# A change to a kernel

A Trainium2 kernel in raw Bass. Each change is traced through the code before it is run; then its result is given, and at the end why.

## The inputs

From the reference program:

~~~python
D_MODEL = 1024
BATCH = 1
SEQ = 1024
DEPTH = 2
DEC_BATCH = 8
DEC_SEQ = 4
PAST_LEN = 8192
PAGE_SIZE = 128
N_EVEN = (DEPTH + 1) // 2
N_ODD = DEPTH // 2
MLA_HEADS = 8
MLA_NOPE = 64
MLA_ROPE = 32
MLA_V = 64
MLA_Q_LORA = 384
MLA_KV_LORA = 256
MLA_WIDTH = MLA_HEADS * MLA_V
MLA_SCALE = (MLA_NOPE + MLA_ROPE) ** -0.5
ROPE_THETA = 10000.0
S5_GROUPS = 32
S5_GROUP_CH = 16
S5_STATE = 64
S5_WIDTH = S5_GROUPS * S5_GROUP_CH
NSA_HEADS = 16
NSA_KV_GROUPS = 2
NSA_REP = NSA_HEADS // NSA_KV_GROUPS
NSA_HEAD_DIM = 64
NSA_WIDTH = NSA_HEADS * NSA_HEAD_DIM
NSA_KV_WIDTH = NSA_KV_GROUPS * NSA_HEAD_DIM
NSA_BLOCK = 64
NSA_TOPK = 16
NSA_WINDOW = 512
NSA_QCHUNK = 64
NSA_SCALE = NSA_HEAD_DIM ** -0.5
FORCED_BONUS = float(NSA_REP + 1)
Q_BLOCK = 128
EPS = 1e-6
EVEN_SIZES = (MLA_Q_LORA, MLA_KV_LORA, MLA_ROPE, MLA_WIDTH, S5_WIDTH, S5_WIDTH)
EVEN_IN = sum(EVEN_SIZES)
ODD_SIZES = (NSA_WIDTH,) + (NSA_KV_WIDTH,) * 6 + (3 * NSA_HEADS, NSA_WIDTH)
ODD_IN = sum(ODD_SIZES)
~~~

The reference program's inputs, by name, type and shape:

~~~text
x_prompt: float32 [1, 1024, 1024]
x_sample: float32 [8, 4, 1024]
cache_mla: float32 [1, 640, 128, 288]
state_s5: float32 [1, 8, 32, 64, 2]
cache_nsa_kv: float32 [1, 640, 128, 4, 2, 64]
state_nsa_win: float32 [1, 8, 512, 2, 2, 64]
page_table: int32 [8, 64]
norm_even: float32 [1, 1024]
w_in_even: float32 [1, 1024, 2208]
mla_g_q: float32 [1, 384]
mla_g_kv: float32 [1, 256]
mla_w_uq: float32 [1, 384, 8, 96]
mla_w_uk: float32 [1, 256, 8, 64]
mla_w_uv: float32 [1, 256, 8, 64]
s5_lambda_re: float32 [1, 32, 64]
s5_lambda_im: float32 [1, 32, 64]
s5_log_dt: float32 [1, 32]
s5_b_re: float32 [1, 32, 64, 16]
s5_b_im: float32 [1, 32, 64, 16]
s5_c_re: float32 [1, 32, 16, 64]
s5_c_im: float32 [1, 32, 16, 64]
s5_d: float32 [1, 32, 16]
s5_w_glu: float32 [1, 512, 512]
s5_b_glu: float32 [1, 512]
w_out_even: float32 [1, 1024, 1024]
norm_odd: float32 [1, 1024]
w_in_odd: float32 [1, 1024, 2864]
nsa_pe_k: float32 [1, 64, 64]
nsa_pe_v: float32 [1, 64, 64]
nsa_phi1_k: float32 [1, 4096, 64]
nsa_phi2_k: float32 [1, 64, 64]
nsa_phi1_v: float32 [1, 4096, 64]
nsa_phi2_v: float32 [1, 64, 64]
w_out_odd: float32 [1, 1024, 1024]
norm_final: float32 [1024]
~~~

## The kernel

This version passes the check below. Parts that the changes do not touch are left out, as marked.

~~~python
from contextlib import ExitStack
import numpy as np
import concourse.bass as bass
import concourse.mybir as mybir
F32 = mybir.dt.float32
I32 = mybir.dt.int32
ALU = mybir.AluOpType
ACT = mybir.ActivationFunctionType
AX = mybir.AxisListType.X
ds = bass.ds
P = 128
D_MODEL, SEQ, DB, DT = 1024, 1024, 8, 4
NS = DB * DT
NTOK = SEQ + NS
NTILE = SEQ // P
KD = D_MODEL // P
PAST, PAGE = 8192, 128
NPAGE = PAST // PAGE
POOL = (DB * NPAGE * 5 + 3) // 4
EPS = 1e-6
NEG = -1e30
MH, NOPE, ROPE, MV = 8, 64, 32, 64
QL, KVL = 384, 256
ROW = KVL + ROPE
# ... lines 25 to 33 left out
NH, NG, HD = 16, 2, 64
# ... lines 35 to 37 left out
KVW = NG * HD
# ... lines 39 to 41 left out
BLK, WIN = 64, 512
# ... lines 43 to 50 left out
def next_iteration(nc, sems):
    for s in sems:
        nc.gpsimd.sem_clear(s)
    nc.all_engine_barrier()
# ... lines 55 to 70 left out
class TilePrep:
    def __init__(self, nc, c, S, x, h, hT, st, g):
        self.nc, self.c, self.S, self.x, self.h, self.hT, self.st, self.g = nc, c, S, x, h, hT, st, g
# ... lines 74 to 76 left out
        nc, S, st = self.nc, self.S, self.st
# ... lines 78 to 82 left out
        nc, S, st = self.nc, self.S, self.st
# ... lines 84 to 89 left out
    def turn(self, pe, n):
        nc, S = self.nc, self.S
        pe.wait_ge(S["rs"], 2)
        for k in range(KD):
            t = nc.tensor.transpose(self.c["bank"][:, k // 4, (k % 4) * n:(k % 4 + 1) * n], self.h[:n, k * P:(k + 1) * P], self.c["ident"][:n, :n])
        t.then_inc(S["T"], 1)
    def turned(self, dve, n):
        nc, S = self.nc, self.S
        dve.wait_ge(S["T"], 1)
        for b in range(2):
            nc.vector.tensor_tensor(self.hT[:, 4 * b:4 * b + 4, :n], self.c["bank"][:, b, :4 * n].rearrange("p (k t) -> p k t", k=4),
                                    self.g[:, 4 * b:4 * b + 4].unsqueeze(2).broadcast_to((P, 4, n)), ALU.mult).then_inc(S["hT"], 1)
    def alone(self, n, src):
        nc, S = self.nc, self.S
# ... lines 104 to 122 left out
        def sb(name, shape):
            return ctx.enter_context(nc.sbuf_tensor(name, shape, F32))
# ... lines 125 to 133 left out
        rows = sb("ev_rows", [P, ROW])
# ... lines 135 to 140 left out
        S = {n: cleared(nc, ctx, "ev_s_" + n) for n in names}
        bank = c["bank"]
# ... lines 143 to 200 left out
                        t = nc.tensor.transpose(bank[:, 7, k * n:(k + 1) * n], cqn[:n, k * P:(k + 1) * P], c["ident"][:n, :n])
                    pe.wait_ge(S["rows"], 1)
                    for k in range(2):
                        t = nc.tensor.transpose(bank[:, 2, k * n:(k + 1) * n], rows[:n, k * P:(k + 1) * P], c["ident"][:n, :n])
                    t = nc.tensor.transpose(bank[:QD, 2, 2 * n:3 * n], rows[:n, ROW - QD:ROW], c["ident"][:n, :n])
# ... lines 206 to 253 left out
def attention(nc, c, block, S, buf, units, qT, kdim):
    bank = c["bank"]
# ... lines 256 to 258 left out
    def width(u):
        return units[u]["nblk"] * P
# ... lines 261 to 266 left out
    def _(pe):
        def scores(u):
            unit = units[u]
# ... lines 270 to 274 left out
            for lo in range(0, w, 512):
                hi = min(w, lo + 512)
                t = nc.tensor.matmul(scores_ps(u)[:, lo:hi], qT[:kdim, unit["q0"]:unit["q0"] + P], unit["kT"][:, lo:hi], start=True, stop=True)
            t.then_inc(S["sc"], 1)
        def values(u):
            unit = units[u]
            pe.wait_ge(S["exp"], u + 1)
            if u >= 1:
                pe.wait_ge(S["pT"], u)
            for b in range(unit["nblk"]):
                t = nc.tensor.transpose(pT_ps[:, b * P:(b + 1) * P], p[:, u % 2, b * P:(b + 1) * P], c["ident"][:])
            t.then_inc(S["tr"], 1)
        def weighted(u):
            unit = units[u]
# ... lines 289 to 296 stand in the diff
        scores(0)
        for u in range(n):
            if ("pe", u) in side:
                side["pe", u](pe)
            if u + 1 < n:
                scores(u + 1)
            values(u)
# ... lines 304 to 307 left out
    def _(act):
        for u in range(n):
            act.wait_ge(S["mx"], u + 1)
            if u >= 2:
                act.wait_ge(S["tr"], u - 1)
                act.wait_ge(S["rd"], u - 1)
            nc.scalar.activation(p[:, u % 2, :width(u)], scores_ps(u)[:, :width(u)], ACT.Exp, bias=nmax[:, u % 2:u % 2 + 1],
# ... lines 315 to 318 left out
    def _(dve):
        link = Chain(dve, S["dv"])
        def maximum(u):
            dve.wait_ge(S["sc"], u + 1)
            for lo, m in units[u]["masks"]:
                link(nc.vector.tensor_tensor(scores_ps(u)[:, lo:lo + P], scores_ps(u)[:, lo:lo + P], m, ALU.add))
            nc.vector.tensor_reduce(nmax[:, u % 2:u % 2 + 1], scores_ps(u)[:, :width(u)], AX, ALU.max, negate=True).then_inc(S["mx"], 1)
        def turned(u):
# ... lines 327 to 330 left out
            dve.wait_ge(S["tr"], u + 1)
            if u >= 2:
                dve.wait_ge(S["pv"], u - 1)
            nc.vector.tensor_copy(pT[:, u % 2, :width(u)], pT_ps[:, :width(u)]).then_inc(S["pT"], 1)
        def out(u):
            dve.wait_ge(S["pv"], u + 1)
# ... lines 337 to 351 left out
def mla_prompt(nc, a, d, c, act_t):
    cqT, ckvT, krT, oa, qlat, qrope = (act_t[k] for k in ("cqT", "ckvT", "krT", "oa", "qlat", "qrope"))
    bank = c["bank"]
    with ExitStack() as ctx:
        ctx.callback(nc.all_engine_barrier)
        def sb(name, shape):
            return ctx.enter_context(nc.sbuf_tensor(name, shape, F32))
# ... lines 359 to 369 left out
        S = {n: cleared(nc, ctx, "mp_s_" + n) for n in ["tab", "w", "pre", "ev"] + ATT_SEMS}
        half = ROPE // 2
# ... lines 372 to 377 left out
        with nc.Fori(0, MH) as h:
            with nc.Block() as block:
# ... lines 380 to 387 left out
                parts = ((0, 512), (512, 512), (SEQ, NS))
# ... lines 389 to 400 left out
                        t = nc.tensor.transpose(bank[:NOPE, 7, k * P:(k + 1) * P], wk[:, k, :], c["ident"][:])
# ... lines 402 to 411 left out
                def dve_before(dve, link):
                    for j, (t0, n) in enumerate(parts):
# ... lines 414 to 419 left out
                        nc.vector.tensor_tensor(qT[NOPE:QD, t0:t0 + n], rt[NOPE:QD, 0, :n], rt[NOPE:QD, 1, :n], ALU.add).then_inc(S["ev"], 1)
                        dve.wait_ge(S["ev"], j + 1)
                    dve.wait_ge(S["pre"], 4)
                    nc.vector.tensor_copy(v[:].rearrange("p i e -> p (i e)"), bank[:, 6, :]).then_inc(S["ev"], 1)
                    nc.vector.tensor_copy(wkT[:].rearrange("p k e -> p (k e)"), bank[:NOPE, 7, 0:2 * P]).then_inc(S["ev"], 1)
# ... lines 425 to 439 left out
class Ring:
# ... lines 441 to 445 left out
        for _, by in order:
# ... lines 447 to 449 left out
    def fill(self, pe, S, name):
# ... lines 451 to 453 left out
        if n >= 4:
            by, count = self.emptied[n - 4]
            pe.wait_ge(S["ev" + by], count)
        return n % 4
    def full(self, eng, S, name):
        n = self.place[name]
        eng.wait_ge(S["tr"], n + 1)
        return n % 4
    def wait_emptied(self, eng, S, name):
        by, count = self.emptied[self.place[name]]
        eng.wait_ge(S["ev" + by], count)
def mla_sample(nc, a, d, c, act_t):
    ckvT, krT, oa, qlat, qrope = (act_t[k] for k in ("ckvT", "krT", "oa", "qlat", "qrope"))
    bank = c["bank"]
    NQ = MH * DT
    GP = 4
    NG4 = NPAGE // GP
    NSG = 4
    NPR = NG4 // 2
    with ExitStack() as ctx:
        ctx.callback(nc.all_engine_barrier)
        def sb(name, shape):
            return ctx.enter_context(nc.sbuf_tensor(name, shape, F32))
        pg = sb("ms_pg", [P, NPAGE, ROW])
# ... lines 478 to 488 left out
        nm = sb("ms_nm", [P, NSG])
        nmn = sb("ms_nmn", [NQ, 1])
        gd = sb("ms_gd", [P, NSG])
        gdn = sb("ms_gdn", [NQ, 1])
        nmt = sb("ms_nmt", [P, NSG])
        gdt = sb("ms_gdt", [P, NSG])
        cm = sb("ms_cm", [P, 1])
        row = sb("ms_row", [1, NQ])
        row4 = sb("ms_row4", [1, NSG, NQ])
        nM = sb("ms_nM", [P, 1])
        one = sb("ms_one", [1, 1])
        w = sb("ms_w2", [P, NSG])
        wd = sb("ms_wd", [P, NSG])
        oc = sb("ms_oc", [P, KVL + 1])
        rd = sb("ms_rd", [NQ, 1])
        ol = sb("ms_ol", [NQ, KVL])
        olT = sb("ms_olT", [P, 2, MH, DB, DT])
        sel = sb("ms_sel", [P, NQ])
        s_w = cleared(nc, ctx, "ms_s_w")
# ... lines 508 to 524 stand in the diff
                nc.vector.memset(qr[:NOPE], 0.0).then_inc(S["done"], 1)
                nc.vector.memset(knew[:NOPE], 0.0).then_inc(S["done"], 1)
                nc.vector.memset(one[:], 1.0).then_inc(S["done"], 1)
                dve.wait_ge(S["done"], 3)
        next_iteration(nc, S.values())
        def fills(main, tail):
            order = []
# ... lines 532 to 552 left out
            order.append((("pT", NSG - 1), "A"))
            return Ring(order)
        def o_ps(sg):
            return bank[:, 6 + sg // 2, (sg % 2) * KVL:(sg % 2 + 1) * KVL]
        def run(b, main, tail, following):
            ring = fills(main, tail)
            with nc.Block() as block:
                @block.sync
# ... lines 561 to 572 stand in the diff
                        pe.wait_ge(s_group[g], 16 * GP)
                        for k in range(2):
                            f = ring.fill(pe, S, (f"k{k}", g))
                            for j in range(GP):
                                t = nc.tensor.transpose(bank[:, f, j * P:(j + 1) * P], pg[:, GP * g + j, k * P:(k + 1) * P], c["ident"][:])
                            t.then_inc(S["tr"], 1)
                        f = ring.fill(pe, S, ("r", g))
                        for j in range(GP):
                            t = nc.tensor.transpose(bank[:QD, f, j * P:(j + 1) * P], pg[:, GP * g + j, ROW - QD:ROW], c["ident"][:])
                        t.then_inc(S["tr"], 1)
# ... lines 583 to 597 left out
                    def new_scores():
# ... lines 599 to 602 left out
                        nc.tensor.matmul(o, qr[:QD, :], knew[:QD, :], start=False, stop=True).then_inc(S["tr"], 1)
                    def new_turn():
                        pe.wait_ge(S["en"], 1)
                        f = ring.fill(pe, S, "pnT")
                        nc.tensor.transpose(bank[:DT, f, 0:NQ], sn[:], c["ident"][:NQ, :NQ]).then_inc(S["tr"], 1)
                    def turn_probs(sg):
# ... lines 609 to 611 left out
                            t = nc.tensor.transpose(bank[:, f, j * P:(j + 1) * P], p[:, sg % 2, j * P:(j + 1) * P], c["ident"][:])
                        t.then_inc(S["tr"], 1)
                    def values(sg):
                        ring.wait_emptied(pe, S, ("pT", sg))
                        if sg == 0:
                            if tail:
                                pe.wait_ge(S["oc"], 1)
                            pe.wait_ge(S["new"], 16)
                            ring.wait_emptied(pe, S, "pnT")
                            nc.tensor.matmul(o_ps(0)[:NQ], pnT[:], new[:, 0:KVL], start=True, stop=False)
                        for j in range(GP):
                            for g in range(4):
                                t = nc.tensor.matmul(o_ps(sg)[g * NQ:(g + 1) * NQ], pT[:, sg % 2, j * P + g * NQ:j * P + (g + 1) * NQ], pg[:, 16 * sg + GP * g + j, 0:KVL],
                                                     start=j == 0 and not (sg == 0 and g == 0), stop=j == GP - 1)
                        t.then_inc(S["pv"], 1)
                    def tail_row():
                        f = ring.fill(pe, S, "row")
                        nc.tensor.transpose(bank[:1, f, 0:P], cm[:], c["ident"][:]).then_inc(S["tr"], 1)
                    def tail_spread():
                        pe.wait_ge(S["wx"], 1)
                        f = ring.fill(pe, S, "nM")
                        nc.tensor.matmul(bank[:, f, 0:1], row4[:].rearrange("p j r -> p (j r)"), one[:], start=True, stop=True).then_inc(S["tr"], 1)
                    def tail_sum():
                        pe.wait_ge(S["oc"], 1)
                        f = ring.fill(pe, S, "osum")
                        nc.tensor.matmul(bank[:NQ, f, 0:KVL + 1], sel[:], oc[:], start=True, stop=True).then_inc(S["tr"], 1)
                    def tail_turn():
# ... lines 639 to 641 left out
                            t = nc.tensor.transpose(bank[:, f, k * NQ:(k + 1) * NQ], ol[:, k * P:(k + 1) * P], c["ident"][:NQ, :NQ])
                        t.then_inc(S["tr"], 1)
# ... lines 644 to 716 left out
                def _(dve):
# ... lines 718 to 801 left out
                        if pi == 2:
                            new_probs()
                        if pi % 2:
                            maximum(pi // 2)
                    dve.wait_ge(S["exp"], NSG)
                    dve.wait_ge(S["en"], 1)
                    V.tensor_copy(nmt[:], nm[:])
                    link(V.tensor_copy(gdt[:], gd[:]))
                    V.tensor_tensor(gdt[:NQ, 0:1], gdt[:NQ, 0:1], gdn[:], ALU.add)
                    link(V.tensor_reduce(cm[:], nm[:], AX, ALU.min))
            next_iteration(nc, S.values())
        run(0, True, False, True)
        with nc.Fori(1, DB - 1) as b:
            run(b, True, True, True)
        run(DB - 1, True, True, False)
        run(DB, False, True, False)
        wv = [pg[:, 2 * k:2 * k + 2, :].rearrange("p j r -> p (j r)")[:, 0:MW] for k in range(2)]
        with nc.Block() as block:
            @block.sync
            def _(sp):
                for k in range(2):
                    sp.dma_start(wv[k], a["mla_w_uv"][0, k * P:(k + 1) * P].rearrange("p h e -> p (h e)")).then_inc(s_w, 16)
            @block.tensor
            def _(pe):
# ... lines 826 to 830 left out
                t.then_inc(S["pv"], 1)
            @block.vector
            def _(dve):
                dve.wait_ge(S["pv"], 1)
                nc.vector.tensor_copy(oa[:NS, NTILE, :], bank[:NS, 0, :]).then_inc(S["done"], 1)
                dve.wait_ge(S["done"], 1)
def s5_matrices(nc, a, d, c, m):
    bank = c["bank"]
    with ExitStack() as ctx:
        ctx.callback(nc.all_engine_barrier)
        def sb(name, shape):
            return ctx.enter_context(nc.sbuf_tensor(name, shape, F32))
# ... lines 843 to 870 left out
        s_zero = cleared(nc, ctx, "sm_s_zero")
# ... lines 872 to 877 left out
        with nc.Block() as block:
            @block.sync
            def _(sp):
# ... lines 881 to 892 left out
                sp.wait_ge(s_zero, 1)
# ... lines 894 to 897 left out
            def _(pool):
                nc.gpsimd.memset(toep[:], 0.0).then_inc(s_zero, 1)
# ... lines 900 to 914 left out
                        t = nc.tensor.transpose(bank[:, 0, (2 * i + hf) * P:(2 * i + hf + 1) * P], c_in[:, i, hf, :], c["ident"][:])
# ... lines 916 to 919 left out
                        t = nc.tensor.transpose(bank[:, 4 * i + k // 4, (k % 4) * P:(k % 4 + 1) * P], xb[:, i, k].rearrange("p j q -> p (j q)"), c["ident"][:])
# ... lines 921 to 933 left out
            def _(dve):
# ... lines 935 to 945 left out
                turn = 6.283185307179586
# ... lines 947 to 1012 left out
    bank = c["bank"]
# ... lines 1014 to 1018 left out
        def sb(name, shape):
            return ctx.enter_context(nc.sbuf_tensor(name, shape, F32))
# ... lines 1021 to 1030 left out
        S = {n: cleared(nc, ctx, "sp_s_" + n) for n in names}
        for hf in range(2):
# ... lines 1033 to 1117 left out
    bank = c["bank"]
# ... lines 1119 to 1122 left out
        def sb(name, shape):
            return ctx.enter_context(nc.sbuf_tensor(name, shape, F32))
# ... lines 1125 to 1133 left out
        S = {n: cleared(nc, ctx, "ss_s_" + n) for n in names}
# ... lines 1135 to 1151 left out
                    x = nc.tensor.transpose(bank[:, 0, i * P:(i + 1) * P], st_in[:, :, i], c["ident"][:])
# ... lines 1153 to 1166 left out
                    nc.tensor.transpose(bank[:, 4, i * P:(i + 1) * P], hl[:, i].rearrange("p b k -> p (b k)"), c["ident"][:])
                    x = nc.tensor.transpose(bank[:NPAIR, 5, i * P:(i + 1) * P], hlast[:, i, :], c["ident"][:])
# ... lines 1169 to 1195 left out
def even_output(nc, a, d, c, act_t):
    zaT, zbT, oa = act_t["zaT"], act_t["zbT"], act_t["oa"]
    bank = c["bank"]
    with ExitStack() as ctx:
        ctx.callback(nc.all_engine_barrier)
        def sb(name, shape):
            return ctx.enter_context(nc.sbuf_tensor(name, shape, F32))
        gT = sb("eo_g", [P, 4, 512])
        sg = sb("eo_sg", [P, 2, 512])
# ... lines 1205 to 1214 left out
        S = {n: cleared(nc, ctx, "eo_s_" + n) for n in names}
# ... lines 1216 to 1261 left out
        def iteration(after=None, now=None, before=None):
            with nc.Block() as block:
# ... lines 1264 to 1284 left out
                                t = nc.tensor.transpose(bank[:, 0, k * n:(k + 1) * n], sg[:n, 0, k * P:(k + 1) * P], c["ident"][:n, :n])
# ... lines 1286 to 1295 left out
                def _(dve):
                    if now:
# ... lines 1298 to 1301 left out
                        for hf in range(2):
                            dve.wait_ge(S["o"], hf + 1)
                            cols = slice(hf * 512, (hf + 1) * 512)
# ... lines 1305 to 1313 left out
        iteration(after=prompt(0))
        iteration(after=prompt(1), now=prompt(0))
        with nc.Fori(1, NTILE - 1) as i:
            iteration(after=(P, (i + 1) * P, i + 1), now=prompt(i), before=(P, (i - 1) * P, i - 1))
        iteration(after=sample, now=prompt(NTILE - 1), before=prompt(NTILE - 2))
        iteration(now=sample, before=prompt(NTILE - 1))
        iteration(before=sample)
def odd_projection(nc, a, d, c, o):
    kv, ksT, kwT, gate, kTs = (o[k] for k in ("kv", "ksT", "kwT", "gate", "kTs"))
    bank = c["bank"]
    chunks = ((0, 512), (512, 6 * KVW + 3 * NH), (6 * KVW + 3 * NH, 6 * KVW + 3 * NH + 512), (6 * KVW + 3 * NH + 512, ODD_TOK))
    with ExitStack() as ctx:
        ctx.callback(nc.all_engine_barrier)
        def sb(name, shape):
            return ctx.enter_context(nc.sbuf_tensor(name, shape, F32))
# ... lines 1329 to 1339 left out
        S = {n: cleared(nc, ctx, "op_s_" + n) for n in names}
        s_rows = cleared(nc, ctx, "op_s_rows")
        s_zero = cleared(nc, ctx, "op_s_zero")
        with nc.Block() as block:
# ... lines 1344 to 1348 left out
            def _(sp):
# ... lines 1350 to 1353 left out
                for gg in range(NG):
                    sp.dma_start(ksT[HD:HD + 1, gg, :], a["c_kpos"]).then_inc(s_w, 16)
                    sp.dma_start(kwT[HD:HD + 1, gg, :], a["c_kpos"]).then_inc(s_w, 16)
                sp.wait_ge(s_w, 16 * (KD + 5))
        prep = TilePrep(nc, c, S, x, h, hT, st, g)
        def tile(n, tok0, i, prompt, following=None):
            with nc.Block() as block:
                @block.sync
                def _(sp):
                    if prompt:
                        prep.load(sp, P, following(sp))
                    else:
                        sp.dma_start(a["o_nsa_rows_prompt"][0, 0].rearrange("(i p) k g d -> p i (k g d)", p=P), kv[:, :, 0:512]).then_inc(s_rows, 16)
                        sp.dma_start(a["o_nsa_win_prompt"][0, 0].rearrange("(i p) k g d -> p i (k g d)", p=P), kv[:, NTILE - WIN // P:, 512:768]).then_inc(s_rows, 16)
# ... lines 1368 to 1372 left out
                    if not prompt:
# ... lines 1374 to 1377 left out
                        sp.wait_ge(s_rows, 16 * (DB + 3))
                @block.gpsimd
                def _(pool):
                    if prompt:
                        pool.wait_ge(S["tk"], 2)
                        nc.gpsimd.tensor_copy(kv[:, ds(i, 1), :].rearrange("p i c -> p (i c)"), tk[:]).then_inc(S["kv"], 1)
                @block.scalar
                def _(act):
# ... lines 1386 to 1390 left out
                    for j in range(2):
                        act.wait_ge(S["tok"], 3 + j)
                        nc.scalar.activation(zs[:n, 512 * j:512 * (j + 1)], bank[:n, 4 + j, :], ACT.Silu).then_inc(S["z"], 1)
                @block.tensor
                def _(pe):
# ... lines 1396 to 1407 left out
                    if prompt:
                        for j in range(4):
                            lo = (2 * KVW if j < 2 else 4 * KVW) + (j % 2) * HD
                            t = nc.tensor.transpose(bank[:HD, 2, j * n:(j + 1) * n], tk[:n, lo:lo + HD], c["ident"][:n, :n])
                    else:
                        for j in range(2):
                            t = nc.tensor.transpose(bank[:, 2, j * n:(j + 1) * n], tk[:n, (2 + 2 * j) * KVW:(3 + 2 * j) * KVW], c["ident"][:n, :n])
# ... lines 1415 to 1435 left out
        prep.alone(P, d["x1"][0:P, :])
        with nc.Fori(0, NTILE) as i:
            tile(P, i * P, i, True, lambda sp: d["x1"][ds(sp.snap((i + 1) % NTILE) * P, P), :])
            next_iteration(nc, S.values())
        prep.alone(NS, d["x1"][SEQ:NTOK, :])
        tile(NS, SEQ, NTILE, False)
def compress(nc, a, d, c, o):
# ... lines 1443 to 1448 stand in the diff
            return ctx.enter_context(nc.sbuf_tensor(name, shape, F32))
# ... lines 1450 to 1477 stand in the diff
            def _(pool):
                nc.gpsimd.memset(phi[BLK:, :, :, 0:HD], 0.0).then_inc(s_zero, 1)
            def load_weights(eng, half):
                rows = slice(half * BLK, (half + 1) * BLK)
                for kind, (p1, p2, pe) in enumerate((("nsa_phi1_k", "nsa_phi2_k", "nsa_pe_k"), ("nsa_phi1_v", "nsa_phi2_v", "nsa_pe_v"))):
                    eng.dma_start(phi[rows, kind, :, half * HD:(half + 1) * HD], a[p1][0].rearrange("(r x) m -> r x m", x=HD)).then_inc(s_w, 16)
                    eng.dma_start(phi2[rows, kind, :], a[p2][0]).then_inc(s_w, 16)
                    eng.dma_start(pe_sb[rows, kind, :], a[pe][0]).then_inc(s_w, 16)
# ... lines 1486 to 1518 stand in the diff
                    t = nc.tensor.transpose(bank[:2 * NTILE, 6, gg * HD:(gg + 1) * HD], vT[:, gg, :], c["ident"][:HD, :HD])
                t.then_inc(S["out"], 1)
# ... lines 1521 to 1533 stand in the diff
        with nc.Fori(0, DB) as b:
# ... lines 1535 to 1582 stand in the diff
            next_iteration(nc, [*S.values(), *s_half[1]])
        with nc.Block() as block:
            @block.sync
            def _(sp):
                for queue in range(2):
                    sp.wait_ge(s_half[0][queue], 16 * QP)
def nsa_prompt(nc, a, d, c, o):
    kv, ksT, kwT, gate, kcp, vcp, oall = (o[k] for k in ("kv", "ksT", "kwT", "gate", "kcp", "vcp", "oall"))
    bank = c["bank"]
    NC = 2 * NTILE
    with ExitStack() as ctx:
        ctx.callback(nc.all_engine_barrier)
        def sb(name, shape):
            return ctx.enter_context(nc.sbuf_tensor(name, shape, F32))
        qT = sb("np_q", [P, SEQ])
        gh = sb("np_gh", [P, 3, NTILE])
        cmask = sb("np_cmask", [P, NTILE, NC])
        sc = sb("np_sc", [P, NTILE, NC])
# ... lines 1601 to 1607 left out
        s_zero = cleared(nc, ctx, "np_s_zero")
        S = {n: cleared(nc, ctx, "np_s_" + n) for n in ["q", "cs", "cx", "ce", "cp", "ct", "ctt", "cv"] + ATT_SEMS}
        with nc.Block() as block:
            @block.sync
            def _(sp):
                sp.dma_start(cmask[:], a["c_cmask"]).then_inc(s_tab, 16)
                sp.wait_ge(s_zero, 2)
                for gg in range(NG):
                    sp.dma_start(kcp[HD:HD + 1, gg, :], a["c_cpos"]).then_inc(s_tab, 16)
# ... lines 1617 to 1620 left out
            def _(dve):
                nc.vector.memset(qT[HD:HQ], 0.0).then_inc(s_zero, 1)
                nc.vector.memset(kcp[HD:HQ], 0.0).then_inc(s_zero, 1)
                nc.vector.memset(pcT[:], 0.0).then_inc(s_zero, 1)
                dve.wait_ge(s_zero, 3)
        for gg in range(NG):
            with nc.Fori(gg * NR, (gg + 1) * NR) as h:
                with nc.Block() as block:
# ... lines 1629 to 1639 left out
                    def cmp_max(dve, link):
# ... lines 1641 to 1645 left out
                        V.tensor_tensor(sc[:], sc[:], cm[:, 0].unsqueeze(2).broadcast_to((P, NTILE, NC)), ALU.subtract).then_inc(S["cx"], 1)
# ... lines 1647 to 1649 left out
                    def cmp_norm(dve, link):
# ... lines 1651 to 1656 left out
                        V.tensor_tensor(sc[:], sc[:], cm[:, 2].unsqueeze(2).broadcast_to((P, NTILE, NC)), ALU.mult).then_inc(S["cp"], 1)
# ... lines 1658 to 1663 left out
                                t = nc.tensor.transpose(bank[:NC, 7, i * P:(i + 1) * P], sc[:, 4 * half + i, :], c["ident"][:])
                            t.then_inc(S["ct"], 1)
                        return f
                    def cmp_turned(half):
                        def f(dve, link):
                            dve.wait_ge(S["ct"], half + 1)
# ... lines 1670 to 1708 left out
def nsa_sample(nc, a, d, c, o):
    kTs, kcT, vc = (o[k] for k in ("kTs", "kcT", "vc"))
    bank = c["bank"]
    NQ = NH * DT
    GP = 4
    NG4 = NPAGE // GP
# ... lines 1715 to 1718 left out
    with ExitStack() as ctx:
        ctx.callback(nc.all_engine_barrier)
        def sb(name, shape):
            return ctx.enter_context(nc.sbuf_tensor(name, shape, F32))
        qall = sb("ns_qall", [P, NR, NS])
        q = sb("ns_q", [P, NQ])
        pg = sb("ns_pg", [P, NPAGE, 2 * KVW])
# ... lines 1726 to 1756 left out
        s_zero = cleared(nc, ctx, "ns_s_zero")
        names = ["q", "new", "cs", "cx", "ce", "pc", "pcT", "imp", "sel", "co", "tr", "kT", "sc", "s", "mx", "exp", "pt", "pT", "pv", "ob", "st", "dv",
                 "wt", "wk", "ws", "wx", "we", "wp", "wpT", "wo", "nk", "sb"]
        S = {n: cleared(nc, ctx, "ns_s_" + n) for n in names}
        s_group = [cleared(nc, ctx, f"ns_s_group{i}") for i in range(NG4)]
        def load_group(eng, b, gi, js=range(GP)):
            pages = [eng.value_load(c["pages"][0:1, ds(b * NPAGE + GP * gi + j, 1)], min_val=0, max_val=POOL - 1) for j in js]
            for j, page in zip(js, pages):
                eng.dma_start(pg[:, GP * gi + j, :], a["cache_nsa_kv"][0, ds(page, 1)].rearrange("a p k g d -> (a p) (k g d)")[:, 2 * KVW:4 * KVW]).then_inc(s_group[gi], 16)
# ... lines 1766 to 1768 left out
        def load_next(eng, b, queue):
            nxt = eng.snap((b + 1) % DB)
# ... lines 1771 to 1793 left out
        with nc.Fori(0, DB) as b:
            with nc.Block() as block:
# ... lines 1796 to 1803 left out
                def _(pool):
                    pool.wait_ge(S["sel"], 1)
                    for gi in range(NG4):
                        pool.wait_ge(S["s"], gi + 1)
                        cols = s[:, gi * 512:(gi + 1) * 512].rearrange("p (n k) -> p n k", k=BLK)
                        nc.gpsimd.tensor_tensor(cols, cols, selb[:, gi * 8:(gi + 1) * 8].unsqueeze(2).broadcast_to((NQ, 512 // BLK, BLK)), ALU.add).then_inc(S["sb"], 1)
                @block.scalar
                def _(act):
# ... lines 1812 to 1829 left out
                    for gi in range(NG4):
                        cols = slice(gi * 512, (gi + 1) * 512)
# ... lines 1832 to 1837 left out
                def _(pe):
                    ident = c["ident"]
# ... lines 1840 to 1844 left out
                    def turn(gi):
                        pe.wait_ge(s_group[gi], 16 * GP)
                        if gi >= 2:
                            pe.wait_ge(S["kT"], gi - 1)
                        for j in range(GP):
                            t = nc.tensor.transpose(bank[:, gi % 2, j * P:(j + 1) * P], pg[:, GP * gi + j, 0:KVW], ident[:])
                        t.then_inc(S["tr"], 1)
# ... lines 1852 to 1993 left out
def odd_output(nc, a, d, c, o):
    gate, oall = o["gate"], o["oall"]
    bank = c["bank"]
    with ExitStack() as ctx:
        ctx.callback(nc.all_engine_barrier)
        def sb(name, shape):
            return ctx.enter_context(nc.sbuf_tensor(name, shape, F32))
# ... lines 2001 to 2013 left out
        S = {n: cleared(nc, ctx, "oo_s_" + n) for n in names}
# ... lines 2015 to 2033 left out
                t = nc.tensor.transpose(bank[:, k // 4, (k % 4) * n:(k % 4 + 1) * n], m[:n, k * P:(k + 1) * P], c["ident"][:n, :n])
# ... lines 2035 to 2046 left out
        def main_add(dve, n):
            dve.wait_ge(S["x"], 16)
            for hf in range(2):
                dve.wait_ge(S["mm"], hf + 1)
                cols = slice(hf * 512, (hf + 1) * 512)
# ... lines 2052 to 2067 left out
        def iteration(after=None, now=None, before=None):
# ... lines 2069 to 2114 left out
        iteration(after=(P, 0, prompt_rows(0)))
        iteration(after=(P, P, prompt_rows(1)), now=(P, 0))
        with nc.Fori(1, NTILE - 1) as i:
            iteration(after=(P, (i + 1) * P, prompt_rows(i + 1)), now=(P, i * P), before=(P, prompt_out(i - 1)))
        iteration(after=(NS, SEQ, sample_rows), now=(P, (NTILE - 1) * P), before=(P, prompt_out(NTILE - 2)))
        iteration(now=(NS, SEQ), before=(P, prompt_out(NTILE - 1)))
        iteration(before=(NS, lambda sp: a["o_y_sample"].rearrange("b t d -> (b t) d")))
def build(nc, a):
# ... lines 2123 to 2132 left out
    with ExitStack() as ctx:
        def sb(name, shape, dt=F32):
            return ctx.enter_context(nc.sbuf_tensor(name, shape, dt))
        c = {"ident": sb("ident", [P, P]), "causal": sb("causal", [P, P]), "winlow": sb("winlow", [P, P]),
             "pages": sb("pages", [1, DB * NPAGE], I32),
             "bank": ctx.enter_context(nc.psum_tensor("bank", [P, 8, 512], F32))}
        load_constants(nc, a, c)
        with ExitStack() as even:
            def ev(name, shape):
# ... lines 2142 to 2159 left out
        with ExitStack() as odd:
# ... lines 2161 to 2164 left out
            with ExitStack() as keys:
# ... lines 2166 to 2171 left out
                o["oall"] = odd.enter_context(nc.sbuf_tensor("oall", [P, NTILE, NW], F32, side="right"))
# ... lines 2173 to 2175 left out
def constants():
# ... lines 2177 to 2179 left out
    half = ROPE // 2
# ... lines 2181 to 2184 left out
    step = np.arange(DT)
# ... lines 2186 to 2237 left out
~~~

## The check

Each version is built for the chip and then run in the instruction-level simulator with its race detector on. The run must end, and the outputs must be finite and agree with the reference within bounds. A version can fail by a data race, a semaphore race, a deadlock, NaN or inf, wrong values, a read of memory that it has not written, or a refusal by the build. The simulator fills memory that was never written with NaN and refuses most reads of bytes that still belong to an earlier tile. The race detector takes semaphore waits and drains, with what follows from them, as order. Queue order serves between TensorE's matmuls and transposes, except in the row-tile case below; on another engine it does not order a compute instruction's write after an earlier compute instruction's read, whatever the distance. It also counts as data races, when nothing orders them, two engines on one PSUM bank and 32-partition quadrant, reads included; two matmuls from different row tiles of one tiling mode into one bank and quadrant; and two Pool instructions in which different Q7 cores both read or both write the same 16 partitions, the cores being counted from each operand's start partition. A wait on an engine's compute instruction covers its earlier compute instructions. Most reads of SBUF or PSUM bytes last written under another tensor's name are refused, padding included.

## Change 1, to the kernel above

~~~diff
--- before.py
+++ after.py
@@ -289,8 +289,8 @@
             pe.wait_ge(S["pT"], u + 1)
             if u >= 1:
                 pe.wait_ge(S["o"], u)
-            for lo in range(0, P, HD):
-                for b in range(unit["nblk"]):
+            for b in range(unit["nblk"]):
+                for lo in range(0, P, HD):
                     t = nc.tensor.matmul(o_ps(u)[lo:lo + HD], pT[:, u % 2, b * P + lo:b * P + lo + HD], unit["v"](b), start=b == 0, stop=b == unit["nblk"] - 1)
             t.then_inc(S["pv"], 1)
         buf["pe_before"](pe)
@@ -508,17 +508,17 @@
         names = ["new", "q", "tr", "evD", "evA", "sc", "mx", "exp", "en", "pv", "dv", "wx", "ww", "oc", "done"]
         S = {n: cleared(nc, ctx, "ms_s_" + n) for n in names}
         s_group = [cleared(nc, ctx, f"ms_s_group{i}") for i in range(NG4)]
-        def load_group(eng, b, gi):
-            _, pages = nc.values_load_multi_w_load_instructions(c["pages"][0:1, ds(b * NPAGE + GP * gi, GP)], engines=[mybir.EngineType.SP], min_val=0, max_val=POOL - 1)
+        def load_quarter(eng, b, sg):
+            _, pages = nc.values_load_multi_w_load_instructions(c["pages"][0:1, ds(b * NPAGE + 4 * GP * sg, 4 * GP)], engines=[mybir.EngineType.SP], min_val=0, max_val=POOL - 1)
             for j, page in enumerate(pages):
-                eng.dma_start(pg[:, GP * gi + j, :], a["cache_mla"][0, ds(page, 1)].rearrange("a p r -> (a p) r")).then_inc(s_group[gi], 16)
+                eng.dma_start(pg[:, 4 * GP * sg + j, :], a["cache_mla"][0, ds(page, 1)].rearrange("a p r -> (a p) r")).then_inc(s_group[4 * sg + j // GP], 16)
         with nc.Block() as block:
             @block.sync
             def _(sp):
                 sp.dma_start(mask[:], a["c_mla_new"]).then_inc(s_w, 16)
                 sp.dma_start(sel[:], a["c_mla_sel"]).then_inc(s_w, 16)
-                for gi in range(NG4):
-                    load_group(sp, 0, gi)
+                for sg in range(NSG // 2):
+                    load_quarter(sp, 0, sg)
                 sp.wait_ge(s_w, 32)
             @block.vector
             def _(dve):
@@ -561,12 +561,17 @@
                 def _(sp):
                     if main:
                         sp.dma_start(new[:], a["o_mla_rows_sample"][0, ds(b, 1)].rearrange("b t r -> (b t) r")).then_inc(S["new"], 16)
+                        for sg in range(NSG // 2, NSG):
+                            for gi in range(4 * sg, 4 * sg + 4):
+                                sp.sem_clear(s_group[gi])
+                            load_quarter(sp, b, sg)
                     if following:
                         nxt = sp.snap(b + 1) if not isinstance(b, int) else b + 1
-                        for gi in range(NG4):
-                            sp.wait_ge(S["pv"], gi // 4 + 1)
-                            sp.sem_clear(s_group[gi])
-                            load_group(sp, nxt, gi)
+                        for sg in range(NSG // 2):
+                            sp.wait_ge(S["pv"], sg + 1)
+                            for gi in range(4 * sg, 4 * sg + 4):
+                                sp.sem_clear(s_group[gi])
+                            load_quarter(sp, nxt, sg)
                 @block.tensor
                 def _(pe):
                     def turn(g):
@@ -1443,6 +1448,7 @@
     kv, kcT, vc, kcp, vcp = (o[k] for k in ("kv", "kcT", "vc", "kcp", "vcp"))
     bank = c["bank"]
     HP = NPAGE // 2
+    NC = 2 * NTILE
     with ExitStack() as ctx:
         ctx.callback(nc.all_engine_barrier)
         def sb(name, shape):
@@ -1450,28 +1456,33 @@
         phi = sb("cm_phi", [P, 2, HD, P])
         phi2 = sb("cm_phi2", [P, 2, HD])
         pe_sb = sb("cm_pe", [P, 2, HD])
-        bias = sb("cm_bias", [P, 2])
-        pg = sb("cm_pg", [P, 2, HP, 2 * KVW])
-        hid = sb("cm_hid", [P, 2, 2 * HP])
+        bias = sb("cm_bias", [HD, P])
+        ones = sb("cm_ones", [HD, 2 * HP])
+        pg = sb("cm_pg", [P, 2, 2, HP, KVW])
+        hid = sb("cm_hid", [P, 2, P])
+        hidT = sb("cm_hidT", [P, 2, 2, 2 * HP])
         vT = sb("cm_vT", [HD, NG, 2 * NTILE])
         s_w = cleared(nc, ctx, "cm_s_w")
         s_zero = cleared(nc, ctx, "cm_s_zero")
-        names = ["acc", "hid", "out", "ev", "dv"]
+        names = ["acc", "hid", "tr", "hidT", "out", "ev", "dv"]
         S = {n: cleared(nc, ctx, "cm_s_" + n) for n in names}
         s_half = [[cleared(nc, ctx, f"cm_s_half{i}{j}") for j in range(2)] for i in range(2)]
         QP = HP // 2
-        UN = 4
-        def load_half(eng, queue, b, hf):
+        UN = 16
+        def load_half(eng, kind, queue, b, hf):
             for j in range(queue * QP, (queue + 1) * QP, UN):
-                pages = [eng.value_load(c["pages"][0:1, ds(b * NPAGE + hf * HP + j + i, 1)], min_val=0, max_val=POOL - 1) for i in range(UN)]
+                _, pages = nc.values_load_multi_w_load_instructions(c["pages"][0:1, ds(b * NPAGE + hf * HP + j, UN)], engines=[kind], min_val=0, max_val=POOL - 1)
                 for i, page in enumerate(pages):
-                    eng.dma_start(pg[:, hf, j + i, :],
-                                  a["cache_nsa_kv"][0, ds(page, 1)].rearrange("a p k g d -> (a p) (k g d)")[:, 0:2 * KVW]).then_inc(s_half[hf][queue], 16)
-        def hidden(kind, n, rhs):
-            for half in range(2):
-                cols = slice(half * HD, (half + 1) * HD)
-                for x in range(HD):
-                    t = nc.tensor.matmul(bank[cols, kind, 0:n], phi[:, kind, x, cols], rhs(x), start=x == 0, stop=x == HD - 1)
+                    eng.dma_start(pg[:, hf, :, j + i, :],
+                                  a["cache_nsa_kv"][0, ds(page, 1)].rearrange("a p k g d -> (a p) k (g d)")[:, 0:2, :]).then_inc(s_half[hf][queue], 16)
+        SP, AC = mybir.EngineType.SP, mybir.EngineType.Activation
+        def hidden(out, n, step, parts, cols):
+            for m in range(parts):
+                kind = 2 * m // parts
+                nc.tensor.matmul(out[m * step:m * step + n], ones[kind * 32:kind * 32 + 1, 0:n], bias[kind * 32:kind * 32 + 1, :], start=True, stop=False)
+            for x in range(HD):
+                for m in range(parts):
+                    t = nc.tensor.matmul(out[m * step:m * step + n], cols(m, x), phi[:, 2 * m // parts, x, :], start=False, stop=x == HD - 1)
             return t
         with nc.Block() as block:
             @block.gpsimd
@@ -1486,33 +1497,35 @@
             @block.sync
             def _(sp):
                 load_weights(sp, 0)
-                load_half(sp, 0, 0, 0)
+                load_half(sp, SP, 0, 0, 0)
             @block.scalar
             def _(act):
                 load_weights(act, 1)
-                load_half(act, 1, 0, 0)
+                load_half(act, AC, 1, 0, 0)
                 act.wait_ge(S["acc"], 1)
-                nc.scalar.activation(bias[:, 0:1], bank[:, 0, 0:1], ACT.Copy).then_inc(S["hid"], 1)
-                nc.scalar.activation(bias[:, 1:2], bank[:, 1, 0:1], ACT.Copy).then_inc(S["hid"], 1)
-                act.wait_ge(S["acc"], 3)
-                act.wait_ge(S["hid"], 2)
                 for kind in range(2):
-                    nc.scalar.activation(hid[:, kind, 0:2 * NTILE], bank[:, kind, 0:2 * NTILE], ACT.Silu, bias=bias[:, kind:kind + 1]).then_inc(S["hid"], 1)
+                    nc.scalar.activation(bias[kind * 32:kind * 32 + 1, :], bank[kind * 32:kind * 32 + 1, 0, 0:P], ACT.Copy).then_inc(S["hid"], 1)
+                act.wait_ge(S["acc"], 2)
+                act.wait_ge(S["hid"], 3)
+                for m in range(4):
+                    nc.scalar.activation(hid[32 * m:32 * m + NTILE, 0, :], bank[32 * m:32 * m + NTILE, 1, 0:P], ACT.Silu).then_inc(S["hid"], 1)
             @block.tensor
             def _(pe):
                 pe.wait_ge(s_w, 16 * 12)
-                pe.wait_ge(s_zero, 2)
-                for kind in range(2):
-                    t = hidden(kind, 1, lambda x: pe_sb[:, kind, x:x + 1])
+                pe.wait_ge(s_zero, 3)
+                for x in range(HD):
+                    for kind in range(2):
+                        t = nc.tensor.matmul(bank[kind * 32:kind * 32 + 1, 0, 0:P], pe_sb[:, kind, x:x + 1], phi[:, kind, x, :], start=x == 0, stop=x == HD - 1)
                 t.then_inc(S["acc"], 1)
-                pe.wait_ge(S["hid"], 2)
-                for kind in range(2):
-                    hidden(kind, 2 * NTILE, lambda x: kv[:, :, kind * KVW:(kind + 1) * KVW].rearrange("p i (g x) -> p i g x", g=NG)[:, :, :, x]).then_inc(S["acc"], 1)
-                pe.wait_ge(S["hid"], 4)
+                pe.wait_ge(S["hid"], 3)
+                hidden(bank[:, 1, 0:P], NTILE, 32, 4, lambda m, x: kv[:, :, m * HD + x]).then_inc(S["acc"], 1)
+                pe.wait_ge(S["hid"], 7)
+                nc.tensor.transpose(bank[:, 2, 0:P], hid[:, 0, :], c["ident"][:]).then_inc(S["tr"], 1)
+                pe.wait_ge(S["hidT"], 1)
                 for kind in range(2):
                     for half in range(2):
                         rows = slice(half * HD, (half + 1) * HD)
-                        t = nc.tensor.matmul(bank[:HD, 4 + half, kind * 2 * NTILE:(kind + 1) * 2 * NTILE], phi2[rows, kind, :], hid[rows, kind, 0:2 * NTILE], start=True, stop=True)
+                        t = nc.tensor.matmul(bank[:HD, 4 + half, kind * NC:(kind + 1) * NC], phi2[rows, kind, :], hidT[rows, 0, kind, 0:NC], start=True, stop=True)
                 t.then_inc(S["out"], 1)
                 pe.wait_ge(S["ev"], 4)
                 for gg in range(NG):
@@ -1521,13 +1534,17 @@
             @block.vector
             def _(dve):
                 nc.vector.memset(phi[:BLK, :, :, HD:], 0.0).then_inc(s_zero, 1)
+                nc.vector.memset(ones[:], 1.0).then_inc(s_zero, 1)
+                nc.vector.memset(hid[:, 0, :], 0.0).then_inc(S["hid"], 1)
                 nc.vector.memset(vcp[:], 0.0).then_inc(S["dv"], 1)
                 dve.wait_ge(S["dv"], 1)
+                dve.wait_ge(S["tr"], 1)
+                nc.vector.tensor_copy(hidT[:, 0, :, 0:NC].rearrange("p k (g i) -> p k g i", g=NG), bank[:, 2, 0:P].rearrange("p (k g s) -> p k g s", k=2, g=NG)[:, :, :, 0:NTILE]).then_inc(S["hidT"], 1)
                 dve.wait_ge(S["out"], 1)
                 for half in range(2):
                     for kind, dst in ((0, kcp[:HD]), (1, vT[:])):
                         nc.vector.tensor_copy(dst[:, :, half * NTILE:(half + 1) * NTILE],
-                                              bank[:HD, 4 + half, kind * 2 * NTILE:(kind + 1) * 2 * NTILE].rearrange("p (i g) -> p g i", g=NG)).then_inc(S["ev"], 1)
+                                              bank[:HD, 4 + half, kind * 2 * NTILE:(kind + 1) * 2 * NTILE].rearrange("p (g i) -> p g i", g=NG)).then_inc(S["ev"], 1)
                 dve.wait_ge(S["out"], 2)
                 nc.vector.tensor_copy(vcp[:2 * NTILE], bank[:2 * NTILE, 6, 0:NG * HD]).then_inc(S["ev"], 1)
         next_iteration(nc, S.values())
@@ -1535,48 +1552,50 @@
             with nc.Block() as block:
                 @block.sync
                 def _(sp):
-                    load_half(sp, 0, b, 1)
-                    sp.wait_ge(S["acc"], 2)
+                    load_half(sp, SP, 0, b, 1)
+                    sp.wait_ge(S["acc"], 1)
                     sp.sem_clear(s_half[0][0])
-                    load_half(sp, 0, sp.snap((b + 1) % DB), 0)
+                    load_half(sp, SP, 0, sp.snap((b + 1) % DB), 0)
                 @block.scalar
                 def _(act):
-                    load_half(act, 1, b, 1)
+                    load_half(act, AC, 1, b, 1)
                     for hf in range(2):
-                        for kind in range(2):
-                            act.wait_ge(S["acc"], 2 * hf + kind + 1)
-                            if hf:
-                                act.wait_ge(S["out"], kind + 1)
-                            nc.scalar.activation(hid[:, kind, :], bank[:, kind, 0:2 * HP], ACT.Silu, bias=bias[:, kind:kind + 1]).then_inc(S["hid"], 1)
+                        act.wait_ge(S["acc"], hf + 1)
+                        nc.scalar.activation(hid[:, hf, :], bank[:, hf, 0:P], ACT.Silu).then_inc(S["hid"], 1)
                         if hf == 0:
                             act.sem_clear(s_half[0][1])
-                            load_half(act, 1, act.snap((b + 1) % DB), 0)
+                            load_half(act, AC, 1, act.snap((b + 1) % DB), 0)
                 @block.tensor
                 def _(pe):
+                    def turn(hf):
+                        pe.wait_ge(S["hid"], hf + 1)
+                        nc.tensor.transpose(bank[:, 2 + hf, 0:P], hid[:, hf, :], c["ident"][:]).then_inc(S["tr"], 1)
                     def products(hf):
+                        pe.wait_ge(S["hidT"], hf + 1)
                         for kind in range(2):
-                            pe.wait_ge(S["hid"], 2 * hf + kind + 1)
                             for half in range(2):
                                 rows = slice(half * HD, (half + 1) * HD)
                                 for gg in range(NG):
-                                    cols = hid[rows, kind, :].rearrange("p (j g) -> p g j", g=NG)[:, gg, :]
+                                    cols = hidT[rows, hf, kind, :].rearrange("p (j g) -> p g j", g=NG)[:, gg, :]
                                     if kind == 0:
                                         t = nc.tensor.matmul(bank[gg * HD:(gg + 1) * HD, 4 + half, hf * HP:(hf + 1) * HP], phi2[rows, 0, :], cols, start=True, stop=True)
                                     else:
                                         t = nc.tensor.matmul(bank[hf * HP:(hf + 1) * HP, 6 + half, gg * HD:(gg + 1) * HD], cols, phi2[rows, 1, :], start=True, stop=True)
-                            t.then_inc(S["out"], 1)
+                        t.then_inc(S["out"], 1)
                     for hf in range(2):
                         pe.wait_ge(s_half[hf][0], 16 * QP)
                         pe.wait_ge(s_half[hf][1], 16 * QP)
-                        for kind in range(2):
-                            if hf:
-                                pe.wait_ge(S["hid"], kind + 1)
-                            hidden(kind, 2 * HP, lambda x: pg[:, hf, :, kind * KVW:(kind + 1) * KVW].rearrange("p j (g x) -> p j g x", g=NG)[:, :, :, x]).then_inc(S["acc"], 1)
-                            if kind == 1:
-                                products(hf)
+                        hidden(bank[:, hf, 0:P], 2 * HP, 2 * HP, 2, lambda kind, x: pg[:, hf, kind].rearrange("p j (g x) -> p (j g) x", g=NG)[:, :, x]).then_inc(S["acc"], 1)
+                    turn(0)
+                    products(0)
+                    turn(1)
+                    products(1)
                 @block.vector
                 def _(dve):
-                    dve.wait_ge(S["out"], 4)
+                    for hf in range(2):
+                        dve.wait_ge(S["tr"], hf + 1)
+                        nc.vector.tensor_copy(hidT[:, hf].rearrange("p k n -> p (k n)"), bank[:, 2 + hf, 0:P]).then_inc(S["hidT"], 1)
+                    dve.wait_ge(S["out"], 2)
                     for half in range(2):
                         nc.vector.tensor_copy(kcT[:, ds(b, 1), half * NPAGE:(half + 1) * NPAGE].rearrange("p b j -> p (b j)"), bank[:, 4 + half, 0:NPAGE]).then_inc(S["ev"], 1)
                         nc.vector.tensor_copy(vc[:, ds(b, 1), half, :].rearrange("p b c -> p (b c)"), bank[:NPAGE, 6 + half, 0:KVW]).then_inc(S["ev"], 1)
~~~

### Trace

1. Hunks in order.
 - Attention `weighted`: the `lo` and `b` loops swap; touches `o_ps(u)` and `pT`.
 - MLA set-up: `load_group` becomes `load_quarter` (16 pages, semaphores `s_group[4*sg..4*sg+3]`); only quarters 0 and 1 are preloaded.
 - MLA `run`: SP clears `s_group[8..15]` and loads quarters 2 and 3 of the current `b`; `following` loads quarters 0 and 1 of the next.
 - Compress buffers: `bias` [64,128], `ones` [64,64], `pg` as [P,2,2,32,128], `hid` [P,2,128], `hidT` [P,2,2,64], semaphores `tr` and `hidT`, `UN` 16.
 - Compress `hidden`: operands exchanged, bias as a K=1 matmul.
 - Compress set-up block: bias rows, four parts at 32-partition steps, transpose in bank 2, copy to `hidT`.
 - Compress loop: one `acc` per half, transposes in banks 2 and 3, one `out` per half.

2. Attention. With `lo`=0 the output is partitions 0–63, with `lo`=64 it is 64–127. Two groups are now open in one bank. The Trainium skill, on PSUM, states that a start clears the bank only on the 32-partition quadrants written: 0,1 against 2,3. All contractions span the full rows, so these are column tiles. The sums survive the interleave, and the last matmul still carries `pv`.

3. MLA data. Can the load of pages 32–63 for `b` overwrite pages still read for `b-1`? Their readers are `turn` and `values(2)`, `values(3)` in the preceding block; `next_iteration` with `nc.all_engine_barrier()` stands between. Quarter 0 of the next batch waits `S["pv"]` 1, quarter 1 waits 2, after `values` of those quarters. Page counts: 16 pages over four semaphores, four DMAs each, 64 = `16 * GP`. For `b`=7 `following` is False but `main` still loads quarters 2 and 3. The data side closes.

4. MLA semaphores, `s_group[0..7]`. PE waits for them in `turn` during run b; `pv` of that quarter comes later in PE order; SP waits for it, clears, and reloads. The next wait is in the next block, beyond the barrier. Ordered.

5. MLA semaphores, `s_group[8..15]`. Run 0: they are zero; SP clears them, then loads; PE's `pe.wait_ge(s_group[g], 16 * GP)` for g=8 can be met only by those loads. After run 0 they stand at 64. Between runs `next_iteration(nc, S.values())` clears the members of `S`; `names` holds no group semaphore, so 64 remains.
 Run 1: SP issues the `new` DMA, then `sp.sem_clear(s_group[8])` to `[11]`, issues 16 DMAs, then clears 12 to 15. In the same block PE reaches `turn(8)`, whose first line is the wait for 64.

6. Does anything order that wait after the clear? PE's waits on `s_group[0..7]` are met by DMAs issued in the previous block. `S["new"]` comes from a DMA issued before the clears, so its arrival says nothing of them. The waits on `evD`, `evA`, `en` and `exp` follow ACT and DVE work, none of which waits on a later SP instruction in the printed lines. The PE order in lines 644 to 716 is left out, but `turn` is printed whole and SP posts no other signal. Thus a delayed SP lets PE pass on the stale 64 and transpose the old pages, or pages being overwritten. The same holds for 12–15, whose clears come still later. By the likely timing SP is first and the values come out right, but the order is not established. The old form cleared each group a block ahead of its next wait.

7. Compress set-up counts. `s_zero` gets Pool 1 and DVE 2, total 3, as waited. `hid`: DVE memset 1, ACT bias 2, total 3; four Silu make 7. ACT's later increments follow `acc` 2, which PE posts after `hid` 3. `s_w` has 12 DMAs. Bias outputs sit at partitions 0 and 32, separate quadrants of bank 0.

8. The bias matmul for kind 1 uses row 32. Does it meet another row tile in one bank and quadrant? With four parts each has its own quadrant; with two, kind 0 has quadrants 0,1 and kind 1 has 2,3. The following matmuls use all 128 rows, a different tiling mode from the K=1 ones. The check names only tiles of one mode.

9. `hid[:, 0, :]` is zeroed whole before ACT fills 8 rows at each 32-step, so the transpose reads written bytes. The copy picks `s` 0–7 of each 32, giving (g i) order; the later evacuation changed to `"p (g i) -> p g i"` accordingly. `kv` column `m*HD+x` with m=2·kind+g agrees with kind = m//2.

10. Compress loop. PE waits on both halves of `s_half[0]`, then posts `acc` 1; SP and ACT clear `s_half[0]` only after that, and the next wait is beyond the barrier. `s_half[1]` is cleared in `next_iteration(nc, [*S.values(), *s_half[1]])`, so its loads at block start are safe. That clear is exactly what the MLA groups 8–15 lack.

11. `turn(hf)` waits `hid` hf+1; DVE waits `tr`; `products` waits `hidT`; DVE waits `out` 2. No cycle. Row tiles by `half` go to different banks, 4/5 and 6/7. ACT reads bank 0 while PE writes bank 1. `pg` keeps its size; small tensors grow by about 2.3 KB, and the total cannot be formed here. Sixteen page registers at once is a build question on which the Trainium skill does not say.

12. The only established fault is step 5: from run 1 on, the clear of `s_group[8..15]` and PE's wait in the same block have no order, and old increments can meet that wait. It should be reported as a semaphore race. What remains doubtful is whether the detector credits the new increments with ordering the wait after the clear.

Verdict before the run: it fails with a semaphore race (chance of passing: 24 in 100).

### Result

The version failed with a semaphore race.

~~~text
SemaphoreRace: PE (I-4656) waits for semaphore $161 ms_s_group8 >= 64 but is not ordered after SP (I-3513) (cleared it to 0), which can make it false again: on hardware the wait may pass before that, after it, or never.
~~~

## Trying a fix

Step 5 found this fault: PE (I-4656) is the wait of `turn(8)` for 64 on `ms_s_group8`, and SP (I-3513) is the unordered `sem_clear` in `main`. Groups 9 to 15 share it. A repair must clear all eight between the blocks, behind the barrier.

~~~diff
--- before.py
+++ after.py
@@ -563,6 +563,4 @@
                         sp.dma_start(new[:], a["o_mla_rows_sample"][0, ds(b, 1)].rearrange("b t r -> (b t) r")).then_inc(S["new"], 16)
                         for sg in range(NSG // 2, NSG):
-                            for gi in range(4 * sg, 4 * sg + 4):
-                                sp.sem_clear(s_group[gi])
                             load_quarter(sp, b, sg)
                     if following:
@@ -815,5 +813,5 @@
                     V.tensor_tensor(gdt[:NQ, 0:1], gdt[:NQ, 0:1], gdn[:], ALU.add)
                     link(V.tensor_reduce(cm[:], nm[:], AX, ALU.min))
-            next_iteration(nc, S.values())
+            next_iteration(nc, [*S.values(), *s_group[8:]])
         run(0, True, False, True)
         with nc.Fori(1, DB - 1) as b:
~~~

Groups 8 to 15 are now zeroed by Pool after each run and before `nc.all_engine_barrier()`, so the next loads and PE's waits both follow the clear; PE has by then consumed all 64 increments. Groups 0 to 7 must stay out of this list, since their next loads are already in flight. No buffer grows. The main risk is a fault in the rewritten `compress`, which the first message may have hidden; its printed counts and banks agree. Chance of passing: 85 in 100.

The patched version passed the check.

The run confirms that moving the clear of groups 8 to 15 behind each run's block removes the race; the two hunks were tested only together, and the patched version was not run on a chip. It cures the fault, and the loads of quarters 2 and 3 still start in the block that uses them. `next_iteration` already had its barrier, so no part of the change is given up. The try said too much with "must": SP could also wait for `S["pv"]` 3 and 4 and clear the groups at the end of the same block, and the barrier would still put those clears before the next wait (not run).

## Why change 1 failed

The message names a wait that is not ordered after a clear that can make it false again. A clear that is ordered after the wait is safe too, as for groups 0 to 7 in step 4; here there was neither order. Before the change, the barrier between blocks parted each clear from the group's next wait. A chip could be harmed too: the Trainium skill's architecture page says engines synchronise only through semaphores, so an early PE would transpose old or half-overwritten pages (not run). An endless wait looks unlikely, since fresh increments follow the clear.

The trace in hindsight. Steps 5 and 6 decided it, and they hold. Step 6 leaned on left-out lines and said so. Recounted: four pages per group at 16 each give 64; the set-up counts of 3, 7 and 12 hold; the small compress buffers grow by 2,296 bytes per partition. The result settles step 12's doubt: the detector does not take the later DMA increments as placing the wait after the clear. The patched version leaves the compress and attention changes as they are and passed, which settles step 11's doubt about sixteen page registers as far as the build and simulator go.

To carry over. Where a semaphore is cleared for reuse, check that the clear is ordered after the waits on the old count and before the new increments and the next wait, by a barrier or another order. Trace a second trip with the count that the first one left.
